# Expert-block capacity lowered to 48 rows inside 64-row blocks, with larger overflow tables and a new home for the routing one-hots

A Trainium2 kernel in raw Bass, reviewed for correctness before it was run.

## The reference

~~~python
import jax
import jax.numpy as jnp
from jax import lax
import numpy as np
D_MODEL = 2048
BATCH = 1
SEQ = 512
DEPTH = 1
CHUNK = 64
WINDOW = 128
WIN_CHUNKS = WINDOW // CHUNK
HEAD_DIM = 64
ATTN_WIDTH = D_MODEL // 2
N_Q_HEADS = ATTN_WIDTH // HEAD_DIM
N_KV_HEADS = 2
Q_PER_KV = N_Q_HEADS // N_KV_HEADS
KV_WIDTH = N_KV_HEADS * HEAD_DIM
POOL_WIDTH = D_MODEL - ATTN_WIDTH
POOL_WINDOWS = (2, 4, 8, 16)
N_POOL_GROUPS = len(POOL_WINDOWS)
POOL_GROUP = POOL_WIDTH // N_POOL_GROUPS
MIX_WIDTH = ATTN_WIDTH + POOL_WIDTH
MIX_IN = ATTN_WIDTH + 2 * KV_WIDTH + POOL_WIDTH
N_MEM = 256
X_HEADS = 4
X_HEAD_DIM = 128
X_WIDTH = X_HEADS * X_HEAD_DIM
N_GROUPS = 4
EXPERTS_PER_GROUP = 8
N_EXPERTS = N_GROUPS * EXPERTS_PER_GROUP
TOP_K = 2
D_FF_EXPERT = D_MODEL // 4
MOE_BLOCK = 128
EPS = 1e-6
NEG_INF = -1e30
kernel_name = "hybrid_swa_pool_memxattn_hmoe"
def rmsnorm(x, g):
    x32 = x.astype(jnp.float32)
    y = x32 * lax.rsqrt(jnp.mean(x32 * x32, axis=-1, keepdims=True) + EPS)
    return (y * g.astype(jnp.float32)).astype(x.dtype)
def alibi_slopes(n):
    return 2.0 ** (-8.0 * jnp.arange(1, n + 1, dtype=jnp.float32) / n)
def chunk_shift(t, n):
    if n == 0:
        return t
    pad = [(0, 0)] * t.ndim
    pad[1] = (n, 0)
    return jnp.pad(t, pad)[:, : t.shape[1]]
def sliding_window_attention(q, k, v, q_g, k_g, sinks):
    B, S, _ = q.shape
    nc = S // CHUNK
    q = rmsnorm(q.reshape(B, S, N_Q_HEADS, HEAD_DIM), q_g)
    k = rmsnorm(k.reshape(B, S, N_KV_HEADS, HEAD_DIM), k_g)
    v = v.reshape(B, S, N_KV_HEADS, HEAD_DIM)
    qc = q.reshape(B, nc, CHUNK, N_KV_HEADS, Q_PER_KV, HEAD_DIM)
    kc = k.reshape(B, nc, CHUNK, N_KV_HEADS, HEAD_DIM)
    vc = v.reshape(B, nc, CHUNK, N_KV_HEADS, HEAD_DIM)
    kb = jnp.concatenate([chunk_shift(kc, n) for n in range(WIN_CHUNKS - 1, -1, -1)], axis=2)
    vb = jnp.concatenate([chunk_shift(vc, n) for n in range(WIN_CHUNKS - 1, -1, -1)], axis=2)
    scores = jnp.einsum('bcqkgd,bcskd->bkgcqs', qc, kb,
                        preferred_element_type=jnp.float32) * (HEAD_DIM ** -0.5)
    i = jnp.arange(CHUNK)[:, None]
    slot = jnp.arange(WINDOW)[None, :]
    dist = jnp.abs(i + (WINDOW - CHUNK) - slot).astype(jnp.float32)
    slopes = alibi_slopes(N_Q_HEADS).reshape(N_KV_HEADS, Q_PER_KV)
    bias = -slopes[:, :, None, None] * dist
    src_chunk = jnp.arange(nc)[:, None] - (WIN_CHUNKS - 1) + slot // CHUNK
    valid = (src_chunk >= 0)[None, None, None, :, None, :]
    scores = jnp.where(valid, scores + bias[None, :, :, None], NEG_INF)
    sink = sinks.astype(jnp.float32).reshape(N_KV_HEADS, Q_PER_KV)[None, :, :, None, None, None]
    sink = jnp.broadcast_to(sink, scores.shape[:-1] + (1,))
    probs = jax.nn.softmax(jnp.concatenate([scores, sink], axis=-1), axis=-1)[..., :WINDOW]
    out = jnp.einsum('bkgcqs,bcskd->bcqkgd', probs.astype(vb.dtype), vb)
    return out.reshape(B, S, ATTN_WIDTH)
def multiscale_pool(u, pool_w, pool_scale):
    B, S, _ = u.shape
    ug = u.reshape(B, S, N_POOL_GROUPS, POOL_GROUP).astype(jnp.float32)
    cs = jnp.cumsum(ug, axis=1)
    count = jnp.arange(1, S + 1, dtype=jnp.float32)
    outs = []
    for gi, w in enumerate(POOL_WINDOWS):
        c = cs[:, :, gi]
        lag = jnp.pad(c[:, : S - w], ((0, 0), (w, 0), (0, 0)))
        mean = (c - lag) / jnp.minimum(count, float(w))[None, :, None]
        outs.append(mean - ug[:, :, gi])
    d = jnp.stack(outs, axis=2).astype(u.dtype)
    y = jnp.einsum('bsgc,gce->bsge', d, pool_w)
    return y.reshape(B, S, POOL_WIDTH) * pool_scale
def memory_cross_attention(h, mem_n, xq_w, xkv_w, xq_g, xk_g, xo_w):
    B, S, _ = h.shape
    M = mem_n.shape[1]
    q = rmsnorm((h @ xq_w).reshape(B, S, X_HEADS, X_HEAD_DIM), xq_g)
    k, v = jnp.split(mem_n @ xkv_w, 2, axis=-1)
    k = rmsnorm(k.reshape(B, M, X_HEADS, X_HEAD_DIM), xk_g)
    v = v.reshape(B, M, X_HEADS, X_HEAD_DIM)
    s = jnp.einsum('bqhd,bmhd->bhqm', q, k, preferred_element_type=jnp.float32) * (X_HEAD_DIM ** -0.5)
    p = jax.nn.softmax(s, axis=-1).astype(v.dtype)
    o = jnp.einsum('bhqm,bmhd->bqhd', p, v).reshape(B, S, X_WIDTH)
    return o @ xo_w
def hierarchical_moe(h, rg_w, rg_b, re_w, re_b, w_gate, w_up, w_down):
    B, S, D = h.shape
    T = B * S
    ht = h.reshape(T, D)
    g_logits = (ht @ rg_w).astype(jnp.float32) + rg_b.astype(jnp.float32)
    g_prob = jax.nn.softmax(g_logits, axis=-1)
    g_sel = jnp.argmax(g_logits, axis=-1)
    g_gate = jnp.take_along_axis(g_prob, g_sel[:, None], axis=-1)
    e_all = jnp.einsum('td,gde->tge', ht, re_w).astype(jnp.float32) + re_b.astype(jnp.float32)
    e_logits = jnp.take_along_axis(e_all, g_sel[:, None, None], axis=1)[:, 0]
    top_v, top_i = lax.top_k(e_logits, TOP_K)
    gate = g_gate * jax.nn.softmax(top_v, axis=-1)
    eid = g_sel[:, None] * EXPERTS_PER_GROUP + top_i
    A = T * TOP_K
    eid_f = eid.reshape(A).astype(jnp.int32)
    tok_f = jnp.repeat(jnp.arange(T, dtype=jnp.int32), TOP_K)
    gate_f = gate.reshape(A)
    order = jnp.argsort(eid_f)
    eid_s, tok_s, gate_s = eid_f[order], tok_f[order], gate_f[order]
    counts = jnp.bincount(eid_f, length=N_EXPERTS).astype(jnp.int32)
    start = jnp.cumsum(counts) - counts
    padded = (counts + MOE_BLOCK - 1) // MOE_BLOCK * MOE_BLOCK
    pad_end = jnp.cumsum(padded)
    pad_start = pad_end - padded
    dest = pad_start[eid_s] + (jnp.arange(A, dtype=jnp.int32) - start[eid_s])
    P = A + N_EXPERTS * MOE_BLOCK
    n_blocks = P // MOE_BLOCK
    slot_tok = jnp.zeros((P,), jnp.int32).at[dest].set(tok_s)
    slot_gate = jnp.zeros((P,), gate_s.dtype).at[dest].set(gate_s)
    blk_start = jnp.arange(n_blocks, dtype=jnp.int32) * MOE_BLOCK
    blk_expert = jnp.minimum(jnp.searchsorted(pad_end, blk_start, side='right'), N_EXPERTS - 1)
    xs = ht[slot_tok].reshape(n_blocks, MOE_BLOCK, D)
    def expert_block(args):
        xb, e = args
        return (jax.nn.silu(xb @ w_gate[e]) * (xb @ w_up[e])) @ w_down[e]
    ys = lax.map(expert_block, (xs, blk_expert)).reshape(P, D)
    ys = ys * slot_gate[:, None].astype(ys.dtype)
    out = jax.ops.segment_sum(ys, slot_tok, num_segments=T)
    return out.reshape(B, S, D)
def setup_inputs(seed: int = 0) -> dict:
    key = jax.random.key(seed)
    ks = jax.random.split(key, 25)
    f32 = jnp.float32
    nrm = lambda k, shape, scale: jax.random.normal(k, shape, f32) * scale
    gain = lambda k, shape: 1.0 + 0.02 * jax.random.normal(k, shape, f32)
    L = DEPTH
    return {
        "x": nrm(ks[0], (BATCH, SEQ, D_MODEL), 1.0),
        "mem": nrm(ks[1], (BATCH, N_MEM, D_MODEL), 1.0),
        "mix_norm_g": gain(ks[2], (L, D_MODEL)),
        "w_in": nrm(ks[3], (L, D_MODEL, MIX_IN), D_MODEL ** -0.5),
        "q_norm_g": gain(ks[4], (L, HEAD_DIM)),
        "k_norm_g": gain(ks[5], (L, HEAD_DIM)),
        "sink_logits": nrm(ks[6], (L, N_Q_HEADS), 0.5),
        "pool_w": nrm(ks[7], (L, N_POOL_GROUPS, POOL_GROUP, POOL_GROUP), POOL_GROUP ** -0.5),
        "pool_scale": gain(ks[8], (L, POOL_WIDTH)),
        "w_out": nrm(ks[9], (L, MIX_WIDTH, D_MODEL), MIX_WIDTH ** -0.5),
        "xattn_norm_g": gain(ks[10], (L, D_MODEL)),
        "mem_norm_g": gain(ks[11], (L, D_MODEL)),
        "xq_w": nrm(ks[12], (L, D_MODEL, X_WIDTH), D_MODEL ** -0.5),
        "xkv_w": nrm(ks[13], (L, D_MODEL, 2 * X_WIDTH), D_MODEL ** -0.5),
        "xq_norm_g": gain(ks[14], (L, X_HEAD_DIM)),
        "xk_norm_g": gain(ks[15], (L, X_HEAD_DIM)),
        "xo_w": nrm(ks[16], (L, X_WIDTH, D_MODEL), X_WIDTH ** -0.5),
        "ffn_norm_g": gain(ks[17], (L, D_MODEL)),
        "router_group_w": nrm(ks[18], (L, D_MODEL, N_GROUPS), D_MODEL ** -0.5),
        "router_group_b": nrm(ks[19], (L, N_GROUPS), 0.01),
        "router_expert_w": nrm(ks[20], (L, N_GROUPS, D_MODEL, EXPERTS_PER_GROUP), D_MODEL ** -0.5),
        "router_expert_b": nrm(ks[21], (L, N_GROUPS, EXPERTS_PER_GROUP), 0.01),
        "expert_w_gate": nrm(ks[22], (L, N_EXPERTS, D_MODEL, D_FF_EXPERT), D_MODEL ** -0.5),
        "expert_w_up": nrm(ks[23], (L, N_EXPERTS, D_MODEL, D_FF_EXPERT), D_MODEL ** -0.5),
        "expert_w_down": nrm(ks[24], (L, N_EXPERTS, D_FF_EXPERT, D_MODEL), D_FF_EXPERT ** -0.5),
    }
def reference(x, mem, mix_norm_g, w_in, q_norm_g, k_norm_g, sink_logits, pool_w, pool_scale,
              w_out, xattn_norm_g, mem_norm_g, xq_w, xkv_w, xq_norm_g, xk_norm_g, xo_w,
              ffn_norm_g, router_group_w, router_group_b, router_expert_w, router_expert_b,
              expert_w_gate, expert_w_up, expert_w_down):
    for l in range(DEPTH):
        h = rmsnorm(x, mix_norm_g[l])
        proj = h @ w_in[l]
        q, k, v, u = jnp.split(proj, [ATTN_WIDTH, ATTN_WIDTH + KV_WIDTH,
                                      ATTN_WIDTH + 2 * KV_WIDTH], axis=-1)
        a = sliding_window_attention(q, k, v, q_norm_g[l], k_norm_g[l], sink_logits[l])
        p = multiscale_pool(u, pool_w[l], pool_scale[l])
        x = x + jnp.concatenate([a, p], axis=-1) @ w_out[l]
        h = rmsnorm(x, xattn_norm_g[l])
        x = x + memory_cross_attention(h, rmsnorm(mem, mem_norm_g[l]), xq_w[l], xkv_w[l],
                                       xq_norm_g[l], xk_norm_g[l], xo_w[l])
        h = rmsnorm(x, ffn_norm_g[l])
        x = x + hierarchical_moe(h, router_group_w[l], router_group_b[l], router_expert_w[l],
                                 router_expert_b[l], expert_w_gate[l], expert_w_up[l],
                                 expert_w_down[l])
    return x
_drawn_inputs = setup_inputs
def setup_inputs(seed=0):
    import zlib
    import numpy as np
    out = dict(_drawn_inputs(seed))
    spreads = {}
    factors = {'mix_norm_g': 2.712,
     'q_norm_g': 6.319,
     'k_norm_g': 8.0,
     'sink_logits': 3.421,
     'xattn_norm_g': 8.0,
     'mem_norm_g': 5.878,
     'xq_norm_g': 5.533,
     'xk_norm_g': 8.0,
     'router_group_b': 32.384,
     'router_expert_b': 47.192,
     'ffn_norm_g': 8.0}
    for name, (base, spread) in spreads.items():
        noise = np.random.default_rng([zlib.crc32(name.encode()), seed]).standard_normal(out[name].shape)
        drawn = base * np.exp(spread * noise) if base else spread * noise
        out[name] = jnp.asarray(drawn.astype(out[name].dtype))
    for name, factor in factors.items():
        out[name] = (out[name] * factor).astype(out[name].dtype)
    return out
~~~

## The kernel before

This version passed the check below.

Parts that the change does not touch are left out, as marked.

~~~python
from contextlib import ExitStack
import concourse.bass as bass
from concourse import mybir
P = 128
F32 = mybir.dt.float32
I32 = mybir.dt.int32
U32 = mybir.dt.uint32
ALU = mybir.AluOpType
ACT = mybir.ActivationFunctionType
AX = mybir.AxisListType.X
ds = bass.ds
D = 2048
S = 512
NT = S // P
KD = D // P
HD = 64
NH = 16
CHUNK = 64
WIN = 3 * CHUNK
QKV = 1280
NCT = 18
NM = 256
XW = 512
XH = 4
XD = 128
POOLT = 8
NG, EPG = 4, 8
NE = NG * EPG
FF = 512
KF = FF // P
EPS = 1e-6
NEG = -1e30
SLOTS = 64
MORE = -(-S // SLOTS) - 1
NOVER = 2 * ((2 * S // (SLOTS + 1) + 1) // 2)
NBLK = NE + NOVER
TCOL = NBLK + 2
EMPTY = 8192
CHK = 2048
NSLOT = 12
NA = 4
NCOL = NG + NE
def hybrid_block(nc, x, mem, mix_norm_g, w_in, q_norm_g, k_norm_g, sink_logits, pool_w, pool_scale,
                 w_out, xattn_norm_g, mem_norm_g, xq_w, xkv_w, xq_norm_g, xk_norm_g, xo_w, ffn_norm_g,
                 router_group_w, router_group_b, router_expert_w, router_expert_b,
                 expert_w_gate, expert_w_up, expert_w_down, out):
    hn_dram = nc.dram_tensor("normed_rows", (S, D), F32, kind="Internal").ap()
    with ExitStack() as ctx:
        def sb(name, shape, dt=F32):
            return ctx.enter_context(nc.sbuf_tensor(name, shape, dt))
        def sem(name):
            return ctx.enter_context(nc.semaphore(name))
        ring = sb("weight_ring", [P, NSLOT * CHK])
        X = sb("residual", [P, NT, D])
        H = sb("transposed_acts", [P, KD, S])
        PB = sb("proj_buffer", [P, NCT * S])
        kx = sb("memory_keys_T", [P, XH, NM])
        vx = sb("memory_values", [P, NM // P, XW])
        ident = sb("identity", [P, P])
        ones = sb("ones", [P, P])
        blk = sb("head_blocks", [P, P])
        NGR = 4 * KD + POOLT + 4
        gT = sb("gains_T", [P, NGR])
        stat = sb("norm_stats", [P, 3, 14])
        psq = sb("square_parts", [P, 2, NT, 4])
        eps = sb("eps", [P, 1])
        sink = sb("sink", [P, NH])
        rbias = sb("router_bias", [P, NCOL])
        sm = sb("softmax_stats", [P, 6, 8])
        cols = sb("slot_columns", [SLOTS, 2], I32)
        io = sb("ramp64", [P, 64])
        tok = sb("token_ids", [P, NT])
        ps = ctx.enter_context(nc.psum_tensor("ps", [P, 8, 512], F32))
        def slot(s):
            return ring[:, s * CHK:(s + 1) * CHK]
        hs = PB[:, 0:2 * D].rearrange("p (b d) -> p b d", b=2)
        proj = PB[:, :].rearrange("p (c s) -> p c s", s=S)
        qx = PB[:, 4096:6144].rearrange("p (h s) -> p h s", s=S)
        SX = PB[:, 6144:8192].rearrange("p (b n) -> p b n", b=2)
        sqx = PB[:, 6144:7168].rearrange("p (b n) -> p b n", b=2)
        rtx = PB[:, 7168:8192].rearrange("p (b n) -> p b n", b=2)
        wr = PB[:, 8192:8192 + KD * NCOL].rearrange("p (k c) -> p k c", c=NCOL)
        tri = PB[:, 8768:8896]
        tidx = PB[0:SLOTS, 8896:8896 + TCOL].bitcast(I32)
        tokf = PB[:, 8960:8960 + TCOL]
        gate = PB[:, 9024:9024 + TCOL]
        meta = PB[0:1, 9088:9088 + NOVER + 1].bitcast(I32)
        y = PB[:, 4096:6144].rearrange("p (n c) -> p n c", c=512)
        spread = PB[:, 6144:6656]
        tramp = PB[:, 6656:7168]
        guT = ps[:, 1, :].rearrange("p (f n) -> p f n", n=P)
        dg = PB[:, 7936:8192].rearrange("p (b n) -> p b n", b=2)
        Hf = H[:, :, :].rearrange("p k s -> p (k s)")
        PTX = Hf[:, 4 * S:4 * S + 1024]
# ... lines 95 to 106 left out
        PT = scr[:, 4608:6144].rearrange("p (j n) -> p j n", n=384)
# ... lines 108 to 119 left out
        G_MIX, G_XAT, G_MEM, G_FFN = 0, KD, 2 * KD, 3 * KD
        G_POOL = 4 * KD
        G_Q, G_K, G_XQ, G_XK = (G_POOL + POOLT + j for j in range(4))
# ... lines 123 to 203 left out
        table_done = sem("table_done")
        table_ready = sem("table_ready")
        xs_clear = sem("xs_clear")
        idx_copied = sem("idx_copied")
# ... lines 208 to 235 left out
        SEQ_K = len(early)
        SEQ_Q = SEQ_K + 1
        SEQ_V = SEQ_Q + 8
        SEQ_U = SEQ_V + 1
        for ct, s in [(8, 2)] + [(ct, ct % 4) for ct in range(8)] + [(9, 0)] + [(ct, 2 + ct % 2) for ct in range(10, NCT)]:
            early.append((s, w_in_v[:, :, ct * P:(ct + 1) * P], P))
        SEQ_POOL = len(early)
        early.append((1, pool_v, 256))
        SEQ_OUT = len(early)
        for n in range(4):
            for c in range(4):
                early.append((c, w_out_v[:, 4 * c:4 * c + 4, n * 512:(n + 1) * 512], 512))
        SEQ_XQ = len(early)
        for c in range(4):
            early.append((c, xq_v[:, 4 * c:4 * c + 4, :], XW))
        SEQ_XO = len(early)
        for c in range(4):
            early.append((c, xo_v[:, c:c + 1, :], D))
        UE = SEQ_XO
        loads_before = []
        for n, (s, _, _) in enumerate(early):
            loads_before.append(sum(1 for m in range(n) if early[m][0] == s))
        early_loads = [sum(1 for e in early if e[0] == s) for s in range(NSLOT)]
        def wait_past(eng, semaphore, value):
            if not isinstance(value, int) or value > 0:
                eng.wait_ge(semaphore, value)
        def chunk(n, width):
            return slot(early[n][0]).rearrange("p (k n) -> p k n", n=width)
        def chunk_landed(eng, n):
            eng.wait_ge(landed[early[n][0]], 16 * (loads_before[n] + 1))
        rq = {}
        def carve(spec):
            at = 4096
            for name, shape in spec:
                n = 1
                for v in shape:
                    n *= v
                v = PB[:, at:at + n]
                if len(shape) == 2:
                    v = v.rearrange("p (a b) -> p a b", b=shape[1])
                elif len(shape) == 3:
                    v = v.rearrange("p (a b c) -> p a b c", b=shape[1], c=shape[2])
                rq[name] = v
                at += n
            assert at <= 8192, at
        carve([("L", (NT, NCOL)), ("gm", (NT,)), ("gs", (NT, NG)), ("eg", (NT, NG)), ("gsum", (NT,)), ("gg", (NT,)),
               ("gh", (NT, NG)), ("ti", (NT,)), ("t8", (NT, EPG)), ("es", (NT, EPG)),
               ("m1", (NT,)), ("m2", (NT,)), ("h1", (NT, EPG)), ("h2", (NT, EPG)), ("dt", (NT,)), ("et", (NT,)),
               ("w1", (NT,)), ("w2", (NT,)), ("tg", (NT, NG, EPG)), ("M1", (NT, NE)), ("M2", (NT, NE)),
               ("M", (NT, NE)), ("R", (NT + 1, NE)), ("over", (NE,)), ("cmp", (NE, MORE)), ("ca", (16 + NE,)),
               ("cb", (16 + NE,)), ("base", (NE,)), ("pos", (NT,)), ("ob", (NT,)), ("ek", (NT,)), ("pc", (NT, MORE)),
               ("q", (NT,)), ("z", (NT,)), ("row", (NT,)), ("bk", (NT,)), ("cand", (NT, EPG)),
               ("fin", (2 * TCOL,)), ("tmp", (NT, NE)), ("thr", (MORE,)), ("one", (NT, TCOL)), ("val", (NT,)), ("ec", (NOVER, NE)), ("ev", (NOVER + 1,)),
               ("P1", (NT, SLOTS)), ("P2", (NT, SLOTS)), ("B1", (NT, 2 * TCOL)), ("B2", (NT, 2 * TCOL))])
        def head_at(n):
            return 8 * (n // 8) + 2 * (n % 4) + (n % 8) // 4
        WINDOW = (((0, WIN, 0),), ((0, CHUNK, P), (CHUNK, P, 0)))
        block = ctx.enter_context(nc.Block())
        gate_v = expert_w_gate[0].rearrange("e (k p) n -> e p k n", p=P)
        up_v = expert_w_up[0].rearrange("e (k p) n -> e p k n", p=P)
        down_v = expert_w_down[0].rearrange("e (k p) n -> e p k n", p=P)
        def expert_chunk(e, j):
            if j < 8:
                return (gate_v, up_v)[j % 2][ds(e, 1), :, 4 * (j // 2):4 * (j // 2) + 4, :].rearrange(
                    "e p k n -> p (e k) n")
            return down_v[ds(e, 1), :, j - 8:j - 7, :].rearrange("e p k n -> p (e k) n")
        def expert_slot(j):
            return (j + 4) % NSLOT
        @block.sync
        def _(sp):
            for t in range(2):
                sp.dma_start(memx[:, t, :], mem[0, t * P:(t + 1) * P, :]).then_inc(mem_in[t], 16)
            sp.wait_ge(gain_in, 16 * 11)
            for n, (s, src, width) in enumerate(early):
                if n == 4:
                    for t in range(NT):
                        sp.dma_start(X[:, t, :], x[0, t * P:(t + 1) * P, :]).then_inc(x_in[t], 16)
                if n == SEQ_OUT + 4:
                    sp.wait_ge(aT_act, 4)
                    sp.wait_ge(aT_dve, 4)
                    sp.wait_ge(used, SEQ_POOL + 1)
                    sp.wait_ge(d_ready, 8)
                    for j in range(8):
                        sp.dma_start(slot(expert_slot(j)).rearrange("p (k n) -> p k n", n=FF),
                                     expert_chunk(0, j)).then_inc(landed[expert_slot(j)], 16)
                last = [m for m in range(n) if early[m][0] == s]
                if last:
                    sp.wait_ge(used, last[-1] + 1)
                sp.dma_start(slot(s).rearrange("p (k n) -> p k n", n=width), src).then_inc(landed[s], 16)
# ... lines 325 to 334 left out
            with sp.Fori(1, NE) as b:
                load_expert(b, b)
            sp.wait_ge(table_ready, 1)
            more = sp.value_load(meta[0:1, NOVER:NOVER + 1], min_val=0, max_val=NOVER)
            with sp.If(more > 0):
                with sp.Fori(0, NOVER) as j:
                    e = sp.value_load(meta[0:1, ds(j, 1)], min_val=0, max_val=NE - 1)
                    load_expert(e, j + NE)
# ... lines 343 to 347 left out
        def _(pool):
            links = [0]
            def link(ins):
                links[0] += 1
                ins.then_inc(pool_link, 1)
                pool.wait_ge(pool_link, links[0])
            g = nc.gpsimd
            g.memset(ones[:, :], 1.0).then_inc(consts, 1)
            g.memset(eps[:, :], EPS).then_inc(eps_set, 1)
            g.iota(io[:, :], pattern=[[1, 64]], base=0, channel_multiplier=0,
                   allow_small_or_imprecise_dtypes=True).then_inc(consts, 1)
            g.iota(tok[:, :], pattern=[[P, NT]], base=0, channel_multiplier=1,
# ... lines 360 to 365 left out
            g.memset(blk[HD:P, HD:P], 1.0).then_inc(consts, 1)
            pool.wait_ge(kx_ready, 2)
            pool.wait_ge(used, 8)
            g.memset(kdup[:, :, 0:CHUNK], 0.0).then_inc(k_padded, 1)
            g.memset(vTp[:, 0:CHUNK], 0.0).then_inc(k_padded, 1)
# ... lines 371 to 375 left out
            link(g.tensor_scalar(dist, mask, -1.0, 0.0, ALU.mult, ALU.max))
            link(g.tensor_scalar(mask, mask, 0.0, None, ALU.max))
            link(g.tensor_tensor(dist, dist, mask, ALU.add))
            link(g.memset(mask, 0.0))
            link(g.memset(mask[0:CHUNK, 2 * CHUNK:3 * CHUNK], NEG))
            link(g.memset(mask[CHUNK:P, 0:CHUNK], NEG))
            for h in range(NH):
                slope = 2.0 ** (-8.0 * (head_at(h) + 1) / NH)
                for at, n, col in WINDOW[h % 2]:
                    part = bias[:, h, at:at + n]
                    link(g.tensor_scalar(part, dist[:, col:col + n], -slope, None, ALU.mult))
                    link(g.tensor_tensor(part, part, mask[:, col:col + n], ALU.add))
            pairs = bias.rearrange("p (j e) n -> p j (e n)", e=2)
            before = [pairs[:, :, 0:CHUNK], pairs[:, :, WIN + CHUNK:WIN + 2 * CHUNK]]
            for part in before:
                g.memset(part, NEG).then_inc(bias_built, 1)
            pool.wait_ge(scores_read, 8)
            for part in before:
                g.memset(part[CHUNK:P], NEG).then_inc(bias_reset, 1)
            for h in range(NH):
                slope = 2.0 ** (-8.0 * (head_at(h) + 1) / NH)
                part = before[h % 2][0:CHUNK, h // 2, :]
                link(g.iota(part, pattern=[[-1, CHUNK]], base=CHUNK, channel_multiplier=1,
                            allow_small_or_imprecise_dtypes=True))
                g.tensor_scalar(part, part, -slope, None, ALU.mult).then_inc(bias_reset, 1)
            pool.wait_ge(ramp_ready, 1)
            for i in range(8):
                lv = i // 2 + 1
                w = 2 ** lv
                u = proj[:, 10 + i, :]
                pool.wait_ge(u_ready, i + 1)
                g.tensor_copy(wsum[:, 0, 16:17], u[:, 0:1])
                link(g.tensor_tensor(wsum[:, 0, 17:528], u[:, 1:512], u[:, 0:511], ALU.add))
                for n in range(1, lv):
                    a, b, sh = (n - 1) % 2, n % 2, 2 ** n
                    link(g.tensor_tensor(wsum[:, b, 16:528], wsum[:, a, 16:528],
                                         wsum[:, a, 16 - sh:528 - sh], ALU.add))
                c = (lv - 1) % 2
                link(g.tensor_tensor(wsum[:, c, 16:32], wsum[:, c, 16:32], ramp[:, lv - 1, :], ALU.mult))
                link(g.tensor_scalar(wsum[:, c, 16:528], wsum[:, c, 16:528], 1.0 / w, None, ALU.mult))
                g.tensor_tensor(u, wsum[:, c, 16:528], u, ALU.subtract).then_inc(d_ready, 1)
                pool.wait_ge(d_ready, i + 1)
            pool.wait_ge(used, SEQ_POOL + 1)
            link(g.memset(tri, 1.0))
            g.affine_select(out=tri, in_=tri, compare_op=ALU.is_gt, fill=0.0, base=0,
                            pattern=[[1, P]], channel_multiplier=-1).then_inc(tri_ready, 1)
            for grp in range(NG):
                pool.dma_start(wr[:, :, NG + grp * EPG:NG + (grp + 1) * EPG],
                               router_expert_w[0, grp].rearrange("(k p) e -> p k e", p=P)).then_inc(router_in, 16)
            pool.dma_start(wr[:, :, 0:NG], router_group_w[0].rearrange("(k p) e -> p k e", p=P)).then_inc(router_in, 16)
            for t in range(NT):
                pool.wait_ge(rows_ready, t + 1)
                pool.dma_start(hn_dram[t * P:(t + 1) * P, :], hs[:, t % 2, :]).then_inc(hn_stored[t % 2], 16)
            for b in range(2):
                pool.wait_ge(hn_stored[b], 32)
            pool.wait_ge(h_turned, 4 * 14)
            g.memset(hs[:, :, :], 0.0).then_inc(xs_clear, 1)
            pool.wait_ge(xs_clear, 1)
            pool.wait_ge(table_ready, 1)
            xs = hs
            def reg(value):
                return value if isinstance(value, int) else pool.to_reg(value)
            g.iota(tramp, pattern=[[1, S]], base=0, channel_multiplier=0,
                   allow_small_or_imprecise_dtypes=True).then_inc(tramp_ready, 1)
            g.tensor_copy(cols[:, 0:1], tidx[:, 0:1]).then_inc(idx_copied, 1)
            pool.wait_ge(idx_copied, 1)
            g.indirect_dma_start(out=xs[0:SLOTS, 0, :], out_offset=None, in_=hn_dram,
                                 in_offset=bass.IndirectOffsetOnAxis(ap=cols[:, 0:1], axis=0),
                                 bounds_check=S - 1, oob_is_err=False).then_inc(gathered[0], 16)
            def step(b, par):
                wait_past(pool, xs_turned, b * 2)
                g.tensor_copy(cols[:, 1 - par:2 - par], tidx[:, ds(b + 1, 1)]).then_inc(idx_copied, 1)
                copied = reg(b + 2)
                pool.wait_ge(table_ready, 1)
                pool.wait_ge(idx_copied, copied)
                g.indirect_dma_start(out=xs[0:SLOTS, 1 - par, :], out_offset=None, in_=hn_dram,
                                     in_offset=bass.IndirectOffsetOnAxis(ap=cols[:, 1 - par:2 - par], axis=0),
                                     bounds_check=S - 1, oob_is_err=False).then_inc(gathered[1 - par], 16)
            step(0, 0)
            step(1, 1)
            with pool.Fori(1, NE // 2) as it:
                b = it * 2
                step(b, 0)
                step(b + 1, 1)
            pool.wait_ge(gathered[0], 16 * (NE // 2 + 1))
            more = pool.value_load(meta[0:1, NOVER:NOVER + 1], min_val=0, max_val=NOVER)
            with pool.If(more > 0):
                with pool.Fori(NE // 2, NBLK // 2) as it:
                    b = it * 2
                    step(b, 0)
                    step(b + 1, 1)
                pool.wait_ge(gathered[0], 16 * (NBLK // 2 + 1))
        @block.scalar
        def _(act):
            a = nc.scalar
            links = [0]
            def link(ins):
                links[0] += 1
                ins.then_inc(act_link, 1)
                act.wait_ge(act_link, links[0])
            grow = PB[0:NGR, 8192:8192 + P]
            for r0, v in ((G_MIX, mix_norm_g), (G_XAT, xattn_norm_g), (G_MEM, mem_norm_g), (G_FFN, ffn_norm_g),
                          (G_POOL, pool_scale)):
# ... lines 479 to 597 left out
            act.wait_ge(gmax_done, 1)
            a.activation(rq["eg"], rq["gs"], ACT.Exp).then_inc(gexp_done, 1)
            act.wait_ge(top_done, 1)
            a.activation(rq["et"], rq["dt"], ACT.Exp).then_inc(texp_done, 1)
            def block_act(b, par):
                act.wait_ge(used, b * 12 + (UE + 8))
# ... lines 604 to 609 left out
                a.activation(y[par * SLOTS:(par + 1) * SLOTS, 0:4:2, :], ps[0:SLOTS, 4:6, :], ACT.Copy).then_inc(y_act, 1)
            act.wait_ge(table_ready, 1)
            block_act(0, 0)
            block_act(1, 1)
            with act.Fori(1, NE // 2) as it:
                b = it * 2
                block_act(b, 0)
                block_act(b + 1, 1)
            more = act.value_load(meta[0:1, NOVER:NOVER + 1], min_val=0, max_val=NOVER)
            with act.If(more > 0):
                with act.Fori(NE // 2, NBLK // 2) as it:
# ... lines 621 to 624 left out
        def _(dve):
# ... lines 626 to 633 left out
            def scale_of(T):
# ... lines 635 to 637 left out
                if T >= 2:
                    dve.wait_ge(h_turned, 4 * T - 4)
                v.tensor_scalar(dg[:, T % 2, :], ident[:, :], stat[:, 2, T:T + 1], None, ALU.mult).then_inc(diag_ready, 1)
            def sum_parts(T, stage):
                dve.wait_ge(parts_done, 16 * stage + 12 + (T - 6) % 4 + 1)
                v.tensor_reduce(stat[:, 0, T:T + 1], psq[:, stage, (T - 6) % 4, :], AX, ALU.add).then_inc(ssq_done, 1)
            def turned(T, dstT, at, gcol):
                for b in range(4):
                    dve.wait_ge(h_turned, T * 4 + b + 1)
                    v.tensor_tensor(dstT[:, 4 * b:4 * b + 4, at:at + P],
                                    ps[:, b, :].rearrange("p (k n) -> p k n", n=P),
                                    wide(gT[:, gcol + 4 * b:gcol + 4 * b + 4].unsqueeze(2), P, 4, P),
# ... lines 650 to 670 left out
            for lv in range(4):
                w = float(2 ** (lv + 1))
                link(v.tensor_scalar(ramp[:, lv, :], cnt16, w, None, ALU.min))
                link(v.reciprocal(ramp[:, lv, :], ramp[:, lv, :]))
                r = v.tensor_scalar(ramp[:, lv, :], ramp[:, lv, :], w, None, ALU.mult)
                if lv < 3:
                    link(r)
# ... lines 678 to 705 left out
            for i in range(8):
# ... lines 707 to 722 left out
                link(v.tensor_tensor(smv[:, 0], smv[:, 0], sinks, ALU.max))
                v.tensor_scalar(sm[:, 1, :], sm[:, 0, :], -1.0, None, ALU.mult).then_inc(max_done, 1)
                v.tensor_tensor(smv[:, 3], sinks, smv[:, 0], ALU.subtract).then_inc(max_done, 1)
                if i == 0:
# ... lines 727 to 768 left out
            def xmax(t):
# ... lines 770 to 772 left out
                link(v.tensor_reduce(sm[:, 0, c], ps[:, b0:b0 + 2, :].rearrange("p b (h n) -> p (b h) n", n=NM),
                                     AX, ALU.max))
                v.tensor_scalar(sm[:, 1, c], sm[:, 0, c], -(XD ** -0.5), None, ALU.mult).then_inc(xmax_done, 1)
            def xnorm(t):
                c = slice(4 * (t % 2), 4 * (t % 2) + 4)
# ... lines 778 to 800 left out
            norm_tiles(10, NT, H, G_FFN)
            r = rq
            dve.wait_ge(logits_done, 1)
            link(v.tensor_tensor(r["L"], ps[:, 4, 0:NT * NCOL].rearrange("p (t c) -> p t c", c=NCOL),
                                 wide(rbias[:, :].unsqueeze(1), P, NT, NCOL), ALU.add))
            LG = r["L"][:, :, 0:NG]
            LE = r["L"][:, :, NG:NCOL].rearrange("p t (g e) -> p t g e", e=EPG)
            def top(vals, width, best, pick, cand):
                link(v.tensor_reduce(best, vals, AX, ALU.max))
                link(v.tensor_tensor(pick, vals, wide(best.unsqueeze(2), P, NT, width), ALU.is_equal))
                link(v.scalar_tensor_tensor(out=cand, in0=pick, scalar=-64.0,
                                            in1=wide(io[:, 0:width].unsqueeze(1), P, NT, width),
                                            op0=ALU.mult, op1=ALU.add))
                link(v.tensor_reduce(r["ti"], cand, AX, ALU.min))
                link(v.tensor_scalar(r["ti"], r["ti"], 64.0, None, ALU.add))
                link(v.tensor_tensor(pick, wide(io[:, 0:width].unsqueeze(1), P, NT, width),
                                     wide(r["ti"].unsqueeze(2), P, NT, width), ALU.is_equal))
            top(LG, NG, r["gm"], r["gh"], r["cand"][:, :, 0:NG])
            v.tensor_tensor(r["gs"], LG, wide(r["gm"].unsqueeze(2), P, NT, NG), ALU.subtract).then_inc(gmax_done, 1)
            link(v.tensor_tensor(r["tg"], LE, wide(r["gh"].unsqueeze(3), P, NT, NG, EPG), ALU.mult))
            link(v.tensor_reduce(r["es"], r["tg"].rearrange("p t g e -> p t e g"), AX, ALU.add))
            top(r["es"], EPG, r["m1"], r["h1"], r["cand"])
            link(v.scalar_tensor_tensor(out=r["t8"], in0=r["h1"], scalar=NEG, in1=r["es"], op0=ALU.mult, op1=ALU.add))
            top(r["t8"], EPG, r["m2"], r["h2"], r["cand"])
            v.tensor_tensor(r["dt"], r["m2"], r["m1"], ALU.subtract).then_inc(top_done, 1)
            for k, name in enumerate(("M1", "M2")):
                link(v.tensor_tensor(r[name].rearrange("p t (g e) -> p t g e", e=EPG),
                                     wide(r["gh"].unsqueeze(3), P, NT, NG, EPG),
                                     wide(r["h1" if k == 0 else "h2"].unsqueeze(2), P, NT, NG, EPG), ALU.mult))
            v.tensor_tensor(r["M"], r["M1"], r["M2"], ALU.add).then_inc(picks, 1)
            dve.wait_ge(gexp_done, 1)
            link(v.tensor_reduce(r["gsum"], r["eg"], AX, ALU.add))
            link(v.reciprocal(r["gg"], r["gsum"]))
            dve.wait_ge(texp_done, 1)
            link(v.tensor_scalar(r["w2"], r["et"], 1.0, None, ALU.add))
            link(v.reciprocal(r["w2"], r["w2"]))
            link(v.tensor_tensor(r["w1"], r["gg"], r["w2"], ALU.mult))
            link(v.tensor_tensor(r["w2"], r["w1"], r["et"], ALU.mult))
            dve.wait_ge(ranks, 1)
            link(v.tensor_copy(r["R"], ps[:, 5, 0:(NT + 1) * NE].rearrange("p (t e) -> p t e", e=NE)))
            link(v.tensor_scalar(r["thr"], io[:, 1:1 + MORE], float(SLOTS), None, ALU.mult))
            link(v.tensor_tensor(r["cmp"], wide(r["R"][:, NT, :].unsqueeze(2), P, NE, MORE),
                                 wide(r["thr"].unsqueeze(1), P, NE, MORE), ALU.is_gt))
            link(v.tensor_reduce(r["over"], r["cmp"], AX, ALU.add))
            link(v.memset(r["ca"], 0.0))
            link(v.memset(r["cb"], 0.0))
            link(v.tensor_copy(r["ca"][:, 16:16 + NE], r["over"]))
            src, dst = r["ca"], r["cb"]
            for sh in (1, 2, 4, 8, 16):
                link(v.tensor_tensor(dst[:, 16:16 + NE], src[:, 16:16 + NE], src[:, 16 - sh:16 + NE - sh], ALU.add))
                src, dst = dst, src
            upto = src[:, 16:16 + NE]
            link(v.tensor_tensor(r["base"], upto, r["over"], ALU.subtract))
            for k in range(2):
                M = r["M1" if k == 0 else "M2"]
                def of_pick(dst_, table):
                    link(v.tensor_tensor(r["tmp"], table, M, ALU.mult))
                    link(v.tensor_reduce(dst_, r["tmp"], AX, ALU.add))
                of_pick(r["pos"], r["R"][:, 0:NT, :])
                of_pick(r["ob"], wide(r["base"].unsqueeze(1), P, NT, NE))
                of_pick(r["ek"], wide(io[:, 0:NE].unsqueeze(1), P, NT, NE))
                link(v.tensor_tensor(r["pc"], wide(r["pos"].unsqueeze(2), P, NT, MORE),
                                     wide(r["thr"].unsqueeze(1), P, NT, MORE), ALU.is_ge))
                link(v.tensor_reduce(r["q"], r["pc"], AX, ALU.add))
                link(v.scalar_tensor_tensor(out=r["row"], in0=r["q"], scalar=-float(SLOTS), in1=r["pos"],
                                            op0=ALU.mult, op1=ALU.add))
                link(v.tensor_scalar(r["z"], r["q"], 0.0, None, ALU.is_equal))
                link(v.scalar_tensor_tensor(out=r["bk"], in0=r["ob"], scalar=float(NE - 1), in1=r["q"],
                                            op0=ALU.add, op1=ALU.add))
                link(v.tensor_tensor(r["ek"], r["ek"], r["bk"], ALU.subtract))
                link(v.tensor_tensor(r["ek"], r["ek"], r["z"], ALU.mult))
                link(v.tensor_tensor(r["bk"], r["bk"], r["ek"], ALU.add))
                v.tensor_tensor(r["P1" if k == 0 else "P2"], wide(io[:, 0:SLOTS].unsqueeze(1), P, NT, SLOTS),
                                wide(r["row"].unsqueeze(2), P, NT, SLOTS), ALU.is_equal).then_inc(onehots, 1)
                link(v.tensor_tensor(r["one"], wide(io[:, 0:TCOL].unsqueeze(1), P, NT, TCOL),
                                     wide(r["bk"].unsqueeze(2), P, NT, TCOL), ALU.is_equal))
                link(v.tensor_scalar(r["val"], tok[:, :], 2.0, float(k + 1), ALU.mult, ALU.add))
                B = r["B1" if k == 0 else "B2"]
                v.tensor_tensor(B[:, :, 0:TCOL], r["one"], wide(r["val"].unsqueeze(2), P, NT, TCOL),
                                ALU.mult).then_inc(onehots, 1)
                v.tensor_tensor(B[:, :, TCOL:2 * TCOL], r["one"],
                                wide(r["w1" if k == 0 else "w2"].unsqueeze(2), P, NT, TCOL),
                                ALU.mult).then_inc(onehots, 1)
                dve.wait_ge(onehots, 3 * k + 3)
            link(v.tensor_tensor(r["ec"], wide(upto.unsqueeze(1), P, NOVER, NE),
                                 wide(io[:, 0:NOVER].unsqueeze(2), P, NOVER, NE), ALU.is_le))
            link(v.tensor_reduce(r["ev"][:, 0:NOVER], r["ec"], AX, ALU.add))
            link(v.tensor_scalar(r["ev"][:, 0:NOVER], r["ev"][:, 0:NOVER], float(NE - 1), None, ALU.min))
            link(v.tensor_copy(r["ev"][:, NOVER:NOVER + 1], upto[:, NE - 1:NE]))
            link(v.tensor_copy(meta, r["ev"][0:1, :]))
            dve.wait_ge(table_done, 1)
            link(v.tensor_copy(r["fin"][0:SLOTS, :], ps[0:SLOTS, 6, 0:2 * TCOL]))
            V = r["fin"][0:SLOTS, 0:TCOL]
            link(v.tensor_copy(gate[0:SLOTS, :], r["fin"][0:SLOTS, TCOL:2 * TCOL]))
            link(v.tensor_copy(gate[SLOTS:P, 0:TCOL - 1], r["fin"][0:SLOTS, TCOL + 1:2 * TCOL]))
            zero = r["one"][0:SLOTS, 0, :]
            yidx = r["one"][0:SLOTS, 1, :].bitcast(I32)
            link(v.tensor_scalar(zero, V, 0.0, float(EMPTY), ALU.is_equal, ALU.mult))
            link(v.scalar_tensor_tensor(out=V, in0=V, scalar=-1.0, in1=zero, op0=ALU.add, op1=ALU.add))
            link(v.tensor_copy(yidx, V))
            link(v.tensor_scalar(tidx, yidx, 1, None, ALU.logical_shift_right))
            link(v.tensor_copy(tokf[0:SLOTS, :], tidx))
            v.tensor_copy(tokf[SLOTS:P, 0:TCOL - 1], tidx[:, 1:TCOL]).then_inc(table_ready, 1)
            def turn_evac(b, par):
                for q in range(2):
# ... lines 906 to 916 left out
            def block_dve(b, par, pair):
                if par == 0 and pair is not None:
                    turn_evac(b + 1, 1 - par)
                    add_parts(pair * 16 - 16, 0)
                dve.wait_ge(sil_ready, b + 1)
                v.tensor_tensor(act_t.rearrange("p (f n) -> p f n", n=SLOTS), sil.rearrange("p (f n) -> p f n", n=SLOTS),
                                guT[:, :, SLOTS:2 * SLOTS], ALU.mult).then_inc(act_ready, 1)
                if par == 0 and pair is not None:
                    add_parts(pair * 16 - 16, 1)
                else:
# ... lines 927 to 931 left out
                v.tensor_copy(y[par * SLOTS:(par + 1) * SLOTS, 1:4:2, :], ps[SLOTS:2 * SLOTS, 4:6, :]).then_inc(y_dve, 1)
            dve.wait_ge(table_ready, 1)
            dve.wait_ge(tramp_ready, 1)
            turn_evac(0, 0)
            block_dve(0, 0, None)
            block_dve(1, 1, None)
            with dve.Fori(1, NE // 2) as it:
                b = it * 2
                block_dve(b, 0, it)
                block_dve(b + 1, 1, it)
            more = dve.value_load(meta[0:1, NOVER:NOVER + 1], min_val=0, max_val=NOVER)
            with dve.If(more > 0):
                with dve.Fori(NE // 2, NBLK // 2) as it:
# ... lines 945 to 953 left out
        def _(pe):
            mm, turn = nc.tensor.matmul, nc.tensor.transpose
            pe.wait_ge(consts, 6)
            pe.wait_ge(gain_in, 16 * 11)
            turn(ps[:, 7, 0:NGR], PB[0:NGR, 8192:8192 + P], ident[0:NGR, 0:NGR]).then_inc(gain_turned, 1)
            def norm_tile(T, src):
                pe.wait_ge(diag_ready, T + 1)
# ... lines 961 to 1033 left out
            for i in range(8):
                t, g = i // 2, i % 2
                for m in (0, 4, 1, 5, 2, 6, 3, 7):
                    hp = slice(m // 4 * HD, (m // 4 + 1) * HD)
                    for at, n, col in WINDOW[m % 2]:
                        ins = mm(ps[:, m // 2, (m % 2) * WIN + at:(m % 2) * WIN + at + n],
                                 proj[hp, 4 * g + m % 4, t * P:(t + 1) * P],
                                 kdup[hp, g, t * P + col:t * P + col + n], start=True, stop=True,
# ... lines 1042 to 1209 left out
            for t in range(NT + 1):
                for s in range(min(t + 1, NT)):
                    ins = mm(ps[:, 5, t * NE:(t + 1) * NE], tri if s == t else ones[:, :], rq["M"][:, s, :],
                             start=(s == 0), stop=(s == min(t, NT - 1)), skip_group_check=True)
            ins.then_inc(ranks, 1)
            pe.wait_ge(onehots, 6)
            for n in range(2 * NT):
                k, t = n // NT, n % NT
                ins = mm(ps[0:SLOTS, 6, 0:2 * TCOL], rq["P1" if k == 0 else "P2"][:, t, :],
                         rq["B1" if k == 0 else "B2"][:, t, :], start=(n == 0), stop=(n == 2 * NT - 1))
            ins.then_inc(table_done, 1)
            xs = hs
            def turn_rows(b, par):
# ... lines 1223 to 1225 left out
                else:
                    rows, copied = pe.to_reg(b * 8 + (16 - 8 * par)), pe.to_reg(b * 2)
                    pe.wait_ge(table_ready, 1)
                    pe.wait_ge(gathered[par], rows)
                    pe.wait_ge(xsT_ready, copied)
# ... lines 1231 to 1254 left out
            def block_pe(b, par, pair):
# ... lines 1256 to 1269 left out
                turn_rows(b + 1, 1 - par)
                behind = par == 0 and pair is not None
                if behind:
                    pe.wait_ge(y_act, b)
# ... lines 1274 to 1280 left out
                if behind:
                    spread_parts(pair * 16 - 16, 1)
                if par == 1 and pair is not None:
                    pe.wait_ge(part_added, pair * 16)
                pe.wait_ge(act_ready, b + 1)
# ... lines 1286 to 1295 left out
            turn_rows(0, 0)
            block_pe(0, 0, None)
            block_pe(1, 1, None)
            with pe.Fori(1, NE // 2) as it:
                b = it * 2
                block_pe(b, 0, it)
                block_pe(b + 1, 1, it)
            more = pe.value_load(meta[0:1, NOVER:NOVER + 1], min_val=0, max_val=NOVER)
            with pe.If(more > 0):
                with pe.Fori(NE // 2, NBLK // 2) as it:
# ... lines 1306 to 1311 left out
_INS = ['x', 'mem', 'mix_norm_g', 'w_in', 'q_norm_g', 'k_norm_g', 'sink_logits', 'pool_w', 'pool_scale', 'w_out',
# ... lines 1313 to 1315 left out
_OUTS = [((1, S, D), 'float32')]
def kernel(**inputs):
# ... lines 1318 to 1323 left out
    for name in _INS:
        a = _np.ascontiguousarray(inputs[name])
        arrays[f"in_{name}_dram"] = a
        args.append(nc.dram_tensor(f"in_{name}_dram", a.shape, _mybir.dt.from_np(a.dtype), kind="ExternalInput").ap())
    for i, (shape, dtype) in enumerate(_OUTS):
        dt = _mybir.dt.from_np(_np.dtype(dtype))
        args.append(nc.dram_tensor(f"out_{i}_dram", shape, dt, kind="ExternalOutput").ap())
# ... lines 1331 to 1335 left out
~~~

## The change

The change lets an expert block take at most 48 assignments while keeping the 64-row block geometry, so any further assignments go to overflow blocks. `MORE`, `NOVER` and everything derived from them grow. The router scratch area no longer has room for everything, so the `P1` and `P2` one-hot matrices move into the row buffer `hs`. The Pool engine now clears that buffer only after the routing table is finished.

~~~diff
--- before.py
+++ after.py
@@ -30,10 +30,10 @@
 KF = FF // P
 EPS = 1e-6
 NEG = -1e30
 SLOTS = 64
-MORE = -(-S // SLOTS) - 1
-NOVER = 2 * ((2 * S // (SLOTS + 1) + 1) // 2)
+MORE = -(-S // 48) - 1
+NOVER = 2 * ((2 * S // 49 + 1) // 2)
 NBLK = NE + NOVER
 TCOL = NBLK + 2
 EMPTY = 8192
 CHK = 2048
@@ -276,18 +276,18 @@
                 elif len(shape) == 3:
                     v = v.rearrange("p (a b c) -> p a b c", b=shape[1], c=shape[2])
                 rq[name] = v
                 at += n
-            assert at <= 8192, at
+            rq["P1"] = PB[:, 2048:2048 + NT * SLOTS].rearrange("p (a b) -> p a b", b=SLOTS); rq["P2"] = PB[:, 2560:2560 + NT * SLOTS].rearrange("p (a b) -> p a b", b=SLOTS); assert at <= 8192, at
         carve([("L", (NT, NCOL)), ("gm", (NT,)), ("gs", (NT, NG)), ("eg", (NT, NG)), ("gsum", (NT,)), ("gg", (NT,)),
                ("gh", (NT, NG)), ("ti", (NT,)), ("t8", (NT, EPG)), ("es", (NT, EPG)),
                ("m1", (NT,)), ("m2", (NT,)), ("h1", (NT, EPG)), ("h2", (NT, EPG)), ("dt", (NT,)), ("et", (NT,)),
                ("w1", (NT,)), ("w2", (NT,)), ("tg", (NT, NG, EPG)), ("M1", (NT, NE)), ("M2", (NT, NE)),
                ("M", (NT, NE)), ("R", (NT + 1, NE)), ("over", (NE,)), ("cmp", (NE, MORE)), ("ca", (16 + NE,)),
                ("cb", (16 + NE,)), ("base", (NE,)), ("pos", (NT,)), ("ob", (NT,)), ("ek", (NT,)), ("pc", (NT, MORE)),
                ("q", (NT,)), ("z", (NT,)), ("row", (NT,)), ("bk", (NT,)), ("cand", (NT, EPG)),
                ("fin", (2 * TCOL,)), ("tmp", (NT, NE)), ("thr", (MORE,)), ("one", (NT, TCOL)), ("val", (NT,)), ("ec", (NOVER, NE)), ("ev", (NOVER + 1,)),
-               ("P1", (NT, SLOTS)), ("P2", (NT, SLOTS)), ("B1", (NT, 2 * TCOL)), ("B2", (NT, 2 * TCOL))])
+               ("B1", (NT, 2 * TCOL)), ("B2", (NT, 2 * TCOL))])
         def head_at(n):
             return 8 * (n // 8) + 2 * (n % 4) + (n % 8) // 4
         WINDOW = (((0, WIN, 0),), ((0, CHUNK, P), (CHUNK, P, 0)))
         block = ctx.enter_context(nc.Block())
@@ -428,8 +428,9 @@
                 pool.dma_start(hn_dram[t * P:(t + 1) * P, :], hs[:, t % 2, :]).then_inc(hn_stored[t % 2], 16)
             for b in range(2):
                 pool.wait_ge(hn_stored[b], 32)
             pool.wait_ge(h_turned, 4 * 14)
+            pool.wait_ge(table_ready, 1)
             g.memset(hs[:, :, :], 0.0).then_inc(xs_clear, 1)
             pool.wait_ge(xs_clear, 1)
             pool.wait_ge(table_ready, 1)
             xs = hs
@@ -837,9 +838,9 @@
             link(v.tensor_tensor(r["w1"], r["gg"], r["w2"], ALU.mult))
             link(v.tensor_tensor(r["w2"], r["w1"], r["et"], ALU.mult))
             dve.wait_ge(ranks, 1)
             link(v.tensor_copy(r["R"], ps[:, 5, 0:(NT + 1) * NE].rearrange("p (t e) -> p t e", e=NE)))
-            link(v.tensor_scalar(r["thr"], io[:, 1:1 + MORE], float(SLOTS), None, ALU.mult))
+            link(v.tensor_scalar(r["thr"], io[:, 1:1 + MORE], 48.0, None, ALU.mult))
             link(v.tensor_tensor(r["cmp"], wide(r["R"][:, NT, :].unsqueeze(2), P, NE, MORE),
                                  wide(r["thr"].unsqueeze(1), P, NE, MORE), ALU.is_gt))
             link(v.tensor_reduce(r["over"], r["cmp"], AX, ALU.add))
             link(v.memset(r["ca"], 0.0))
@@ -861,9 +862,9 @@
                 of_pick(r["ek"], wide(io[:, 0:NE].unsqueeze(1), P, NT, NE))
                 link(v.tensor_tensor(r["pc"], wide(r["pos"].unsqueeze(2), P, NT, MORE),
                                      wide(r["thr"].unsqueeze(1), P, NT, MORE), ALU.is_ge))
                 link(v.tensor_reduce(r["q"], r["pc"], AX, ALU.add))
-                link(v.scalar_tensor_tensor(out=r["row"], in0=r["q"], scalar=-float(SLOTS), in1=r["pos"],
+                link(v.scalar_tensor_tensor(out=r["row"], in0=r["q"], scalar=-48.0, in1=r["pos"],
                                             op0=ALU.mult, op1=ALU.add))
                 link(v.tensor_scalar(r["z"], r["q"], 0.0, None, ALU.is_equal))
                 link(v.scalar_tensor_tensor(out=r["bk"], in0=r["ob"], scalar=float(NE - 1), in1=r["q"],
                                             op0=ALU.add, op1=ALU.add))
~~~

## The check

The check is the build for the chip, then a run in the instruction-level simulator with its race detector on. The run must end, and the outputs must be finite and agree with the reference within bounds. The ways it can end:

A. it passes
B. a data race: two accesses to the same memory (SBUF, PSUM or DRAM) that nothing orders, a PSUM bank conflict among them
C. a semaphore race: a wait that different increments can meet, or an increment or clear that is not ordered with a wait and can change what the wait sees
D. deadlock or hang: instructions wait on each other for ever, whether the build finds the cycle, the simulator stops, or the run times out
E. NaN or inf turns up in an output or on the way
F. wrong values: finite, but they differ from the reference by more than the check allows
G. a read of memory that was never written or still holds another tile's data, or an access out of bounds
H. the build refuses the kernel: no space, an operand or instruction that the hardware rules do not allow, or a check of the builder such as low-precision accumulation
I. the chip stops the program with an error

## The review, before the run

**New sizes.** `MORE` goes from 7 to 10, `NOVER` from 16 to 20, `NBLK` from 48 to 52 and `TCOL` from 50 to 54. A count of c makes ceil(c/48)-1 overflow blocks, and 1024//49 is 20. A count of 512 exceeds 480, so ten thresholds are enough.

**Space.** With `P1` and `P2` the carve would need 4115 columns of 4096. Without them it needs 3603 and ends at 7699, below the assert and below `dg` at 7936. `tidx` ends at 8950, `tokf` at 9014, `gate` at 9078 and `meta` at 9109, all disjoint and inside 9216. `io` has 64 columns and the `TCOL` compare uses 54. The table matmul writes 108 columns of bank 6. These are safe.

**Table logic.** `tri` is strict, so `pos` is an exclusive rank. `q` counts thresholds at or below `pos`, and `row = pos - 48*q` lies in 0..47. Both the thresholds and the subtraction use 48. Rows 48..63 get no one-hot, so V is 0 and the index becomes 8191 >> 1 = 4095. The gather drops it under `bounds_check=S - 1`, and its gate is 0. The values look right.

**Loop counts.** `NBLK` is even, so `Fori(NE // 2, NBLK // 2)` runs ten pairs. The last prefetch reads column 52 of 54. The final Pool wait is 16*27, matching one initial gather and 26 odd-step gathers on `gathered[0]`. The lower threshold makes the overflow branch likelier to run, so a latent fault there is a small risk.

**Clear against the one-hots.** `P1` is PB 2048:2304 and `P2` is 2560:2816, both inside `hs[:, 1, :]` (2048:4096). PE reads them before `table_done`, DVE waits for that before `table_ready`, and Pool now waits for `table_ready` before `g.memset(hs[:, :, :], 0.0)`. That direction is closed. Nothing visible that leads to `table_ready` needs the later Pool work, since `tri_ready` and `router_in` are issued earlier, so no cycle appears.

**Row stores against the one-hots (least trust).** `hs[:, 1, :]` is also the source of the Pool-issued stores `pool.dma_start(hn_dram[t * P:(t + 1) * P, :], hs[:, t % 2, :])` for t = 1 and t = 3. Only Pool is seen waiting for them to finish, with `pool.wait_ge(hn_stored[b], 32)`.

DVE is the new writer of these bytes, through `v.tensor_tensor(r["P1" if k == 0 else "P2"], ...)`. Before the k = 0 write it waits on `logits_done`, `gexp_done`, `texp_done` and `ranks`. Those come from the PE logits, two ACT exponentials and the PE rank matmuls. They need the turned activations, the router weights and `picks`, and none needs the t = 3 store to have been read out.

The producer of `hs` must wait for the t = 1 store before refilling the buffer, which gives `hn_stored[1]` at 16. Nobody refills it after t = 3, so 32 has no waiter but Pool. The new `table_ready` wait orders Pool after DVE, and the needed edge is DVE after the store.

The Trainium skill's DMA: Bandwidth & Descriptors page says the completion semaphore is the ordering a kernel author has. PE finishing its transposes of the same rows says nothing about a DMA reading them. In time, the roughly 1 MB store probably ends during the long router chain on DVE, so values would likely survive. A detector that follows semaphore edges would still see a DMA read and a DVE write on 2048:2304 with nothing between them. The old address in the carve had no such reader.

The doubt left is a wait on `hn_stored` at 32 hidden in the omitted PE, ACT or DVE lines. The old layout gave no reason for one.

**Uninitialised reads.** All 128 partitions of `P1` and `P2` are written before PE reads them, and `hs` is cleared before the gathers. No new operand form appears.

Chances: A 21%, B 66%, C 2%, D 3%, E 1%, F 4%, G 1%, H 1%, I 1%.

Forecast: B.

## The result

The version failed with a data race.

~~~text
RaceCondition: Single-core race (core 0)
WRITE(proj_buffer) without proper synchronization with prior op READ(proj_buffer) that updates hn_stored1 to 32, but this WRITE only waited on hn_stored1 >= 16. The prior op is SDMA packets on SWDGE queue 0 (qPoolDynamic) engines 0,1,2,3,4,5,6,7,8,9,10,11,12,13,14,15 (#8 on engine 0).
Prior Instruction I-669 :  PL DMACopy wait:S[rows_ready]>=4 out=[dt.float32@normed_rows_set+786432:[[2048, 128], [1, 2048]]] in=[dt.float32@proj_buffer_set+2048:[[9216, 128], [1, 2048]]] queue=qPoolDynamic mode=Copy oob_is_err=True cce_op=AluOpType.bypass single_packet=False ant_dge_precooked=False  update:S[hn_stored1]+=16
Current Instruction I-2301 : DVE TensorTensor wait:S[dve_link]>=117 out=[dt.float32@proj_buffer_set+2048:[[9216, 128], [1, 256]]] in=[dt.float32@ramp64_set:[[64, 128], [0, 4], [1, 64]], dt.float32@proj_buffer_set+5668:[[9216, 128], [1, 4], [0, 64]]] op=AluOpType.is_equal  update:S[onehots]++1
~~~

## The repair

A later version passed the same check. Against the failing version:

~~~diff
--- before.py
+++ after.py
@@ -271,19 +271,19 @@
                 for v in shape:
                     n *= v
                 v = PB[:, at:at + n]
                 if len(shape) == 2:
                     v = v.rearrange("p (a b) -> p a b", b=shape[1])
                 elif len(shape) == 3:
                     v = v.rearrange("p (a b c) -> p a b c", b=shape[1], c=shape[2])
                 rq[name] = v
                 at += n
-            rq["P1"] = PB[:, 2048:2048 + NT * SLOTS].rearrange("p (a b) -> p a b", b=SLOTS); rq["P2"] = PB[:, 2560:2560 + NT * SLOTS].rearrange("p (a b) -> p a b", b=SLOTS); assert at <= 8192, at
+            rq["P1"] = Hf[:, 4096:4096 + NT * SLOTS].rearrange("p (a b) -> p a b", b=SLOTS); rq["P2"] = Hf[:, 4352:4352 + NT * SLOTS].rearrange("p (a b) -> p a b", b=SLOTS); assert at <= 8192, at
         carve([("L", (NT, NCOL)), ("gm", (NT,)), ("gs", (NT, NG)), ("eg", (NT, NG)), ("gsum", (NT,)), ("gg", (NT,)),
                ("gh", (NT, NG)), ("ti", (NT,)), ("t8", (NT, EPG)), ("es", (NT, EPG)),
                ("m1", (NT,)), ("m2", (NT,)), ("h1", (NT, EPG)), ("h2", (NT, EPG)), ("dt", (NT,)), ("et", (NT,)),
                ("w1", (NT,)), ("w2", (NT,)), ("tg", (NT, NG, EPG)), ("M1", (NT, NE)), ("M2", (NT, NE)),
                ("M", (NT, NE)), ("R", (NT + 1, NE)), ("over", (NE,)), ("cmp", (NE, MORE)), ("ca", (16 + NE,)),
                ("cb", (16 + NE,)), ("base", (NE,)), ("pos", (NT,)), ("ob", (NT,)), ("ek", (NT,)), ("pc", (NT, MORE)),
                ("q", (NT,)), ("z", (NT,)), ("row", (NT,)), ("bk", (NT,)), ("cand", (NT, EPG)),
                ("fin", (2 * TCOL,)), ("tmp", (NT, NE)), ("thr", (MORE,)), ("one", (NT, TCOL)), ("val", (NT,)), ("ec", (NOVER, NE)), ("ev", (NOVER + 1,)),
                ("B1", (NT, 2 * TCOL)), ("B2", (NT, 2 * TCOL))])
~~~

## Why

**The fault.** The change moves the one-hots into the row buffer: `rq["P1"] = PB[:, 2048:2048 + NT * SLOTS]` and `rq["P2"] = PB[:, 2560:2560 + NT * SLOTS]`. Since `hs = PB[:, 0:2 * D]` is split into two halves of 2048 columns, both lie inside `hs[:, 1, :]`. That half is also the source of `pool.dma_start(hn_dram[t * P:(t + 1) * P, :], hs[:, t % 2, :])` for odd t.

**Reading the message.** The prior operation writes `normed_rows` at element 786432, which is 3 * 128 * 2048, so t = 3. It reads `proj_buffer` at column 2048 for 2048 columns and waits on `rows_ready` at 4.

The current operation is a DVE `is_equal` that writes 256 columns from 2048. Its first input is `ramp64`. Its second is at column 5668, which is where the carve places `row`. This is the `P1` write of the k = 0 pass.

**Order of events.** `hn_stored[1]` gets 16 from the t = 1 store and 16 from the t = 3 store. The tool credits the DVE write with knowledge of only the first 16. The likely source is the refill of this half for t = 3, whose lines are left out.

Only completion of the t = 3 store brings the count to 32, and the one wait for 32 that is shown is Pool's `pool.wait_ge(hn_stored[b], 32)`. On DVE, the visible waits between the logits and the `P1` write are `logits_done`, `gexp_done`, `texp_done`, `ranks` and its own link semaphore. None of them follows from that completion. The DMA read and the DVE write are therefore unordered.

The change also adds `pool.wait_ge(table_ready, 1)` before the `hs` clear. It orders the clear after the use of the one-hots. It cannot hold back a DVE write that comes before `table_ready` is signalled.

**The repair.** The two views move to `Hf[:, 4096:...]` and `Hf[:, 4352:...]`, 256 columns each and disjoint. `Hf` is the flat view of `H`, so they cover `H[:, 8, :]`, part of the transposed FFN activations. The row stores read `hs`, so the one-hots no longer share bytes with the source of those stores. This cures the fault at its root and does not merely silence the check.

The new place needs PE to have finished reading `H` for the router logits before the `P1` write; DVE waits on `logits_done` before any router work. The PE lines are left out, but the repaired version passed. On the later side, PE reads the one-hots before `table_done`, and DVE waits for that before it raises `table_ready`. Work visible behind `table_ready` therefore follows those reads.

**What has nothing to do with it.** The threshold of 48, `MORE`, `NOVER`, `row` and the table widths are unchanged by the repair, and that version passed. The added `table_ready` wait also stays. After the move the clear no longer touches the one-hots, so the wait seems dispensable for them. Removing it is not run.

Another cure would be a DVE wait on `hn_stored[1]` at 32 before the `P1` write (not run).

**Not settled.** The tool reported one pair. `P2` lies over other bytes of the same store source and, by the visible code, lacks the same edge, but no report shows it. Nor does the run show whether any stored value was actually damaged.

## On a chip

The hazard is real on a chip: if DVE wrote before the store had read its source, columns 0:256 (and 512:768 for `P2`) of the stored rows for tokens 384 to 511 could hold zeros and ones, and the expert gathers would then read wrong activations without an error. This rests on the code and on the Trainium skill's page DMA: Bandwidth & Descriptors, where the completion semaphore is the ordering available; the long DVE chain before the write makes the bad timing unlikely, and no chip run is shown.

## The review in hindsight

The review was right, and it named the same pair that the tool reported. The deciding step was to ask who used the new address before the one-hots, and not only who used it afterwards. It found that `hs[:, 1, :]` is the source of the stores for t = 1 and t = 3.

It then counted the semaphore: the refill yields 16, and "Nobody refills it after t = 3, so 32 has no waiter but Pool." The message gives those two numbers, 32 for the store and 16 for the write.

It also separated the two directions. The added `pool.wait_ge(table_ready, 1)` closed the clear after the one-hots, while the store before the one-hots stayed open. It listed the waits on DVE and tested each against the store's completion. Its remaining doubt, a hidden wait for 32 in omitted lines, was stated as a doubt, and the message shows that no such wait reaches this DVE write. No real flaw shows in the step that decided the forecast.

## What to carry to other kernels

When scratch data moves to a new address, list the earlier users of those bytes as well as the later ones, and count a DMA that reads them as a user until its completion semaphore reaches the full count. For stores out of a double buffer, the refill waits do not cover the last store out of each half, so check what orders a new writer of that half after the final count. A wait added on one engine orders what follows on that engine; it does not hold back another engine's earlier write.
